# A change to a kernel

A Trainium2 kernel in raw Bass. Each change is traced through the code before it is run; then its result is given, and at the end why.

## The inputs

From the reference program:

~~~python
D_MODEL = 1024
BATCH = 1
SEQ = 256
DEPTH = 2
N_MIXERS = 2
HEAD_DIM = 64
N_HEADS = D_MODEL // HEAD_DIM
MIX_WIDTH = N_HEADS * HEAD_DIM
N_KV_A = max(1, N_HEADS // 8)
N_KV_B = max(1, N_HEADS // 4)
WINDOW = 128
MOBA_BLOCK = 256
MOBA_TOPK = 3
MOBA_Q_CHUNK = 16
ROPE_THETA = 10000.0
NORM_EPS = 1e-5
NEG = -1e30
N_LAYERS_A = (DEPTH + 1) // 2
N_LAYERS_B = DEPTH // 2
IN_A = 2 * MIX_WIDTH + 2 * N_KV_A * HEAD_DIM
IN_B = 2 * MIX_WIDTH + 2 * N_KV_B * HEAD_DIM
N_ATTN_HEADS = 8
N_KV_HEADS = 2
GQA_GROUP = N_ATTN_HEADS // N_KV_HEADS
ATTN_WIDTH = N_ATTN_HEADS * HEAD_DIM
KV_WIDTH = N_KV_HEADS * HEAD_DIM
ROPE_DIM = HEAD_DIM // 4
ROPE_THETA_2 = 500000.0
DILATED_PATTERNS = ((128, 1), (512, 4), (2048, 16))
ATTN_BLOCK = 128
SSM_HEAD_DIM = 64
SSM_HEADS = 16
SSM_INNER = SSM_HEADS * SSM_HEAD_DIM
SSM_GROUPS = 2
D_STATE = 128
CONV_WIDTH = 4
CHUNK = 128
CONV_CH = SSM_INNER + 2 * SSM_GROUPS * D_STATE
MIX_WIDTH_2 = ATTN_WIDTH + SSM_INNER
Q_END = ATTN_WIDTH
def setup_inputs(seed=0):
    out = dict(first_inputs(seed))
    for name, value in second_inputs(seed + 1).items():
        if name != "x":
            out[name + "_2"] = value
    return out
def setup_inputs(seed=0):
    import zlib
    import numpy as np
    out = dict(_drawn_inputs(seed))
    spreads = {}
    factors = {'norm_g': 4.859,
     'conv_b_2': 4.152,
     'ssm_norm_2': 2.849,
     'norm_ffn_2': 3.151,
     'final_norm_2': 2.86}
    for name, (base, spread) in spreads.items():
        noise = np.random.default_rng([zlib.crc32(name.encode()), seed]).standard_normal(out[name].shape)
        drawn = base * np.exp(spread * noise) if base else spread * noise
        out[name] = __import__('jax').numpy.asarray(drawn.astype(out[name].dtype))
    for name, factor in factors.items():
        out[name] = (out[name] * factor).astype(out[name].dtype)
    return out
~~~

## The kernel

This version passes the check below. Parts that the changes do not touch are left out, as marked.

~~~python
import math
from contextlib import ExitStack
import numpy as np
import concourse.bass as bass
from concourse import mybir
F32 = mybir.dt.float32
F32R = mybir.dt.float32r
BF16 = mybir.dt.bfloat16
I32 = mybir.dt.int32
ALU = mybir.AluOpType
ACT = mybir.ActivationFunctionType
AXX = mybir.AxisListType.X
S, D, P = 256, 1024, 128
M = S // P
KD = D // P
HD = 64
NEG = -1e30
BIG = 3e38
EPS = 1e-5
# ... lines 20 to 27 left out
SH = 16
NCT = CONV // P
# ... lines 30 to 39 left out
BY_VECTOR = (2,)
FLIP_BY_SCALAR = (1, 2, 4)
QC = 3 * P
C_ID, C_U, C_CT = 0, P, 2 * P
# ... lines 44 to 52 stand in the diff
    delta = [t + P * q - u - P * k for q, k in tiles]
    c = np.zeros((P, C_ALL), np.float32)
    c[:, C_ID:C_ID + P] = np.eye(P)
    c[:, C_U:C_U + P] = t <= u
    mult = [(d >= 0) * ((d <= 128).astype(np.float32) + (d % 4 == 0) + (d % 16 == 0)) for d in delta]
    for i, x in enumerate(mult):
        log = np.log(np.maximum(x, 1).astype(np.float64)) / SCALE
        c[:, C_CT + i * P:C_CT + (i + 1) * P] = np.where(x > 0, log, NEG)
    inv = np.float32(10000.0) ** (-np.arange(0, HD, 2, dtype=np.float32) / np.float32(HD))
    for m in range(M):
        ang = (np.arange(P, dtype=np.float32) + P * m)[:, None] * inv[None, :]
        cos, sin = np.cos(ang), np.sin(ang)
        c[:, C_COS + m * HD:C_COS + (m + 1) * HD] = np.concatenate([cos, cos], 1)
        c[:, C_SIN + m * HD:C_SIN + (m + 1) * HD] = np.concatenate([-sin, sin], 1)
    c[:, C_INV:C_INV + 8] = np.float32(500000.0) ** (-np.arange(0, 16, 2, dtype=np.float32) / np.float32(16))
    seen = (
        [(d >= 0) & (d < 128) for d in delta],
        [d >= 0 for d in delta],
    )
    for n, per in enumerate(seen):
# ... lines 73 to 79 stand in the diff
class Step:
    def __init__(self, kind, i, *, loads=None, outs=None, needs=None, first=None, last=None, size=None,
                 buf=None, before=None, src=None, dst=None, k0=None, m=None, n=None, u=None, g=None, j=None,
                 t=None, q=None, bank=None, banks=None, obank=None, block=None, gain=None, added=None,
                 of=None, what=None, rstd=None, att=None, head=None, pair=None, half=None, p=None, pv=None,
                 oev=None, den=None, es=None, z=None, nkv=None, dt=None, kind_of=None, ev=None, rope=None,
                 layer=None, conv=None, soft=None, sums=None, xback=None, bback=None, state=None,
                 decay=None, mg=None):
        self.kind, self.i, self.due, self.low_later = kind, i, None, False
        self.loads, self.outs, self.needs, self.size = loads, outs, needs, size
        self.first, self.last = first, last
        self.buf, self.before, self.src, self.dst, self.k0 = buf, before, src, dst, k0
        self.bank, self.banks, self.obank, self.block = bank, banks, obank, block
        self.m, self.n, self.u, self.g, self.j, self.t, self.q, self.mg = m, n, u, g, j, t, q, mg
        self.gain, self.added, self.of, self.what, self.rstd = gain, added, of, what, rstd
# ... lines 95 to 98 left out
        self.xback, self.bback, self.state, self.decay = xback, bback, state, decay
class Bank:
    def __init__(self, at, before):
        self.at, self.before, self.freed = at, before, None
class Schedule:
    def __init__(self):
        self.steps, self.count, self.blocks, self.banks = [], {}, [], []
        self.parts, self.quarters, self.gains = 0, [], []
        self.soon, self.filled, self.added, self.turned, self.oturned = [], {}, {}, {}, {}
# ... lines 108 to 110 left out
    def step(self, kind, **of):
        s = Step(kind, self.count.get(kind, 0), **of)
        self.count[kind] = s.i + 1
        s.low_later = self.low_later
        self.steps.append(s)
        return s
# ... lines 117 to 133 left out
    def chunk(self, loads, outs, needs, first, last, beside=()):
# ... lines 135 to 147 left out
        for last, (loads, outs, needs) in enumerate(pair):
# ... lines 149 to 174 left out
        b.freed = (s, "vector")
# ... lines 176 to 185 left out
def attention(sc, n):
# ... lines 187 to 192 left out
        b.freed = (o, PARTS[o.kind][0])
# ... lines 194 to 200 left out
    if n < pairs:
        b0, b1 = sc.bank(), sc.bank()
# ... lines 203 to 215 left out
        b.freed = (o, PARTS[o.kind][0])
# ... lines 217 to 228 left out
        sc.last_pv4 = a["pv"][-1]
# ... lines 230 to 240 left out
def add(sc, block, n, m):
    block["evac"][m] = sc.added[n, m] = sc.step("added", n=n, m=m, block=block)
def times_gain(sc, n, m):
    gain = sc.gain_now
    s = sc.quarter("gained", n=n, m=m, gain=gain, added=sc.added.get((n, m)))
    gain["users"].append(s)
    sc.filled[n, m] = s
def turn_x(sc, n, *ms):
    for m in ms or range(M):
        sc.turned[n, m] = sc.turn(sc.filled[n, m], "x", 4 * n, m)
# ... lines 251 to 253 left out
    b.freed = (s, "vector")
    return s
def first_split(sc, of):
    sc.turned[of.n, of.m] = sc.step("first_split", of=of, n=of.n, m=of.m)
def squares(sc, n):
    for m in range(M):
        sc.step("square", n=n, m=m, added=sc.added.get((n, m)))
def factor(sc, what):
    a = sc.step("meansq", what=what, of=sc.count["square"])
    sc.rstd = sc.step("newton", what=what, before=a)
def norm_goes_on(sc, mid):
    def second_half():
        turn_x(sc, 1, 0)
        squares(sc, 0)
    def factors():
        turn_x(sc, 1, 1)
        squares(sc, 1)
        if mid:
            factor(sc, "first")
            normed_residual(sc)
# ... lines 274 to 282 stand in the diff
        s = sc.step("final", m=m, rstd=sc.rstd)
        for n in range(2):
            sc.added[n, m] = s
def project_chunk(sc, w, cols, ks, block, first, last, beside=(), then=()):
# ... lines 287 to 292 left out
def halves(sc, w, cols, a=(), b=(), c=()):
# ... lines 294 to 297 left out
def out_product(sc, w, kt, beside, mid=False):
    sc.low_later = False
# ... lines 300 to 336 left out
        bk.freed = (s, "scalar")
# ... lines 338 to 342 left out
        bk.freed = (s, "scalar")
# ... lines 344 to 354 left out
        b.freed = (s, "vector")
# ... lines 356 to 358 left out
        sc.oturned[half, s.m] = sc.step("split_o", att=a, half=half, m=s.m, of=s)
# ... lines 360 to 364 left out
def mixer_ab(sc, which, w_in, w_out, nkv, mid=False):
# ... lines 366 to 383 left out
        bk.freed = (s, "scalar")
# ... lines 385 to 387 left out
    sc.low_later = True
# ... lines 389 to 397 left out
        sc.gain_now = sc.gain(None)
# ... lines 399 to 407 left out
def hybrid(sc, layer, w, last_gain):
# ... lines 409 to 417 left out
        bk.freed = (s, "vector")
# ... lines 419 to 423 left out
    def back(j):
        b1, b2 = sc.bank(), sc.bank()
        s = sc.step("xback", j=j, banks=(b1, b2), conv=scan["silu", j + 1], sums=scan["sums"])
        b1.freed = b2.freed = (s, "scalar")
        scan["xback", j] = s
# ... lines 429 to 435 stand in the diff
        scan["sums"] = sc.step("sums", bank=bk, before=scan["soft3"])
        bk.freed = (scan["sums"], "vector")
    def decay(g, m, i):
        bk = sc.bank()
        s = sc.step("decay", q=i, mg=(m, g), bank=bk, sums=scan["sums"], bback=scan["bback"])
        bk.freed = (s, "scalar")
        scan["decay", g, m, i] = s
    def state(g):
        bk = sc.bank()
        s = sc.step("state", g=g, bank=bk, xback=scan["xback", g], bback=scan["bback"])
        bk.freed = (s, "scalar")
        scan["state", g] = s
    def scanned(g, m):
        yb = sc.bank()
        for i in range(2):
            last = sc.step("diag", q=i, m=m, g=g, bank=yb, decay=scan["decay", g, m, i], xback=scan["xback", g])
# ... lines 452 to 456 left out
        yb.freed = (y, "vector")
# ... lines 458 to 467 left out
    def turn_y(g, *ms):
        for m in ms or range(M):
            sc.oturned[1 + g, m] = sc.turn(scan["y", g][m], "o", 4 + 4 * g, m)
    def do(f, *x):
        return [lambda: f(*x)]
# ... lines 473 to 480 left out
        before = scan.get(f"soft{n - 1}")
        scan[f"soft{n}"] = sc.step(f"soft{n}", layer=layer, ev=ev, before=before)
    sc.low_later = True
# ... lines 484 to 491 left out
    b = halves(sc, w_in, [(x0, 512)], att(1) + do(sums), do(conv, 0, 0), att(2) + do(conv, 0, 1))
    evac_x(b, 1)
    b = halves(sc, w_in, [(x0 + 512, 512)], do(conv_silu, 0) + att(3), do(conv, 1, 0), att(4) + do(conv, 1, 1))
    evac_x(b, 2)
    scan["gain"] = sc.gain(("ssm_norm", layer))
    b = halves(sc, w_in, [(z0, 512)], do(conv_silu, 1) + att(5) + do(fill_gates, sc, a, 0, None), do(conv, 2, 0) + do(bback),
               do(back, 0) + do(conv, 2, 1))
    scan["z", 0] = evacs(sc, b, "ev_z", j=0, kind_of="h")
    sc.goes_on(do(conv_silu, 2) + do(turn_gates, sc, a, 0))
    b = halves(sc, w_in, [(z0 + 512, 512)], do(decay, 0, 0, 0) + do(decay, 0, 0, 1) + do(state, 0),
               do(back, 1) + do(scanned, 0, 0), do(decay, 0, 1, 0) + do(decay, 0, 1, 1))
    scan["z", 1] = evacs(sc, b, "ev_z", j=1, kind_of="h")
    sc.goes_on(do(scanned, 0, 1) + do(group_norm, 0))
# ... lines 505 to 512 stand in the diff
    hturn = []
    for u in range(NUP):
        b = sc.block(2 * UPW)
# ... lines 516 to 524 left out
        pend.append(sc.quarter("ev_up", u=u, block=b, rstd=sc.rstd))
        b["evac"] = 2 * pend[-1:]
    sc.gain_now = sc.gain(last_gain)
    b0, b1 = sc.block(512), sc.block(512)
    def down(j):
        return ([(2 * D, (w["down"], 0, D, [2 * j, 2 * j + 1]))],
                [(b, 512, [("h", 2 * j + i, i * D + n * 512) for i in range(2)]) for n, b in enumerate((b0, b1))],
# ... lines 532 to 537 left out
    if layer == 0:
        def first_block_ends():
            for m in range(M):
                add(sc, b0, 0, m)
                times_gain(sc, 0, m)
# ... lines 543 to 551 stand in the diff
            add(sc, (b0, b1)[n], n, m)
            sc.step("square", n=n, m=m, added=sc.added[n, m])
        def scaled(n, m):
            return sc.step("scaled", n=n, m=m, gain=sc.gain_now)
        def first_rows_end():
# ... lines 557 to 560 left out
            ms.append(sc.step("meansq", what="out", m=0, of=sc.count["square"]))
        ms = []
        sc.two_chunks(ends, True, [first_rows_end], ())
        rs = sc.step("newton", what="out", m=0, before=ms[0])
        sc.step("result", m=0, rstd=rs)
# ... lines 566 to 571 left out
        rs = sc.step("newton", what="out", m=1, before=ms[1])
        sc.step("result", m=1, rstd=rs, before=first, added=second)
def build_schedule(w):
    sc = Schedule()
    bk = sc.bank()
    s = sc.step("columns", bank=bk)
    bk.freed = (s, "vector")
# ... lines 579 to 582 left out
    first = first_turn(sc, 0, 1)
    sc.step("piece")
    sc.step("piece")
    first_split(sc, first)
# ... lines 587 to 592 stand in the diff
        squares(sc, 0)
    sc.soon += [second, lambda: (squares(sc, 1), factor(sc, "h"))]
    sc.gain_now = sc.gain(("norm_g", 1))
    mixer_ab(sc, "a", w["in_a"], w["out0"], 2)
    mixer_ab(sc, "b", w["in_b"], w["out1"], 4, True)
    hybrid(sc, 0, w["h"][0], ("norm_mix", 1))
    hybrid(sc, 1, w["h"][1], ("final", 0))
# ... lines 600 to 606 stand in the diff
        return {("chunk", 0): [], ("rest", 0): [(2, 0)],
                ("chunk", 1): [(2, 1), (3, 0)], ("rest", 1): [(3, 1)]}[s.kind, s.i]
    return [(s.i + AHEAD, 0 if s.kind == "chunk" else 1)]
def half_of(c, half):
# ... lines 611 to 617 stand in the diff
    "scores": ("tensor", "vector", "scalar"), "flip": ("tensor", "vector"), "pv": ("tensor",),
    "flip4": ("tensor", "vector"), "scalar_flip4": ("tensor", "scalar"), "pv4": ("tensor",),
    "oev4": ("scalar",), "vector_oev4": ("vector",), "oev": ("scalar",), "vector_oev": ("vector",), "sink": ("vector", "scalar"), "den": ("vector",), "gate": ("gpsimd",),
# ... lines 621 to 627 stand in the diff
}
def build(nc, t):
    def w3(ap):
# ... lines 631 to 634 left out
    sc = build_schedule(w)
    chunks = [s for s in sc.steps if s.kind == "chunk"]
# ... lines 637 to 639 left out
    def at(name, shape, dt, where=None):
        size = math.prod(shape[1:]) * (2 if dt == BF16 else 4)
        size = -(-size // 32) * 32
        if where is None:
            where = place[0]
            place[0] += size
        else:
            at.end = max(at.end, where + size)
        return nc.alloc_sbuf_tensor_at(name, shape, dt, offset=where), where + size
    def keep(name, shape, dt=F32):
        return at(name, shape, dt)[0]
    at.end = 0
    h = keep("h", [P, M, D])
    xT = [keep("xT_hi", [P, KD, S], F32R), keep("xT_lo", [P, KD, S], F32R)]
    oT = [keep("oT_hi", [P, 12, S], F32R), keep("oT_lo", [P, 12, S], F32R)]
# ... lines 655 to 658 left out
    raw = [keep(f"raw{i}", [P, CH]) for i in range(RAW)]
    hi = [keep(f"hi{i}", [P, CH], F32R) for i in range(SPLIT)]
    lo = [keep(f"lo{i}", [P, CH], F32R) for i in range(SPLIT)]
# ... lines 662 to 670 stand in the diff
    rms = keep("rms", [P, 3, M])
    rmy = keep("rmy", [P, 3, 4])
    newt = keep("newt", [P, 3, 2])
    power = keep("power", [P, 2])
    posi = keep("posi", [P, M], I32)
    posf = keep("posf", [P, M])
    trig = keep("trig", [P, M, 2, 16])
    sinks = keep("sinks", [P, 2, 16])
    small = keep("small", [P, 2, 3, 16])
    taps = keep("taps", [P, 10 * NCT])
    convw = taps[:, 0:8 * NCT].rearrange("p (l t c) -> p l t c", l=2, t=4)
    convb = taps[:, 8 * NCT:10 * NCT].rearrange("p (l c) -> p l c", l=2)
    shift = keep("shift", [P, 16, M])
    esink = keep("esink", [P, 16, M])
    dens = keep("dens", [P, 8, M])
    totals = keep("totals", [P, 16, M])
    ident, upper = cst[:, C_ID:C_ID + P], cst[:, C_U:C_U + P]
# ... lines 688 to 700 left out
    def plan(tag, hybrid_):
        b = {}
        p = [base]
        def put(name, shape, dt=F32, where=None):
            x, e = at(f"{tag}_{name}", shape, dt, p[0] if where is None else where)
            b[name + "_at"] = (p[0] if where is None else where)
            if where is None:
                p[0] = e
            b[name] = x
            return e
# ... lines 711 to 735 left out
        if hybrid_:
            e = put("cb", [P, M, 2, P], where=q_at)
            put("bt", [P, 2, P], where=e)
            put("xin", [P, M, 512])
            put("st", [P, SSM], where=b["xin_at"])
            put("cT", [P, NCT, S])
            e = put("E0", [P, 4, P], where=b["prob0_at"])
            e = put("E1", [P, 4, P], where=e)
            put("MT0", [P, 4, P], where=e)
            e = put("xgd", [P, SSM], where=b["kT_at"])
            put("MT1", [P, 4, P], where=e)
            put("da", [P, 3, M * SH], where=b["z_at"])
            put("rest", [P, P], where=b["rot2_at"])
            put("xs", [P, M, SSM])
            for i in range(2):
                put(f"acc{i}", [P, 2, S], where=b["xs_at"] + 4 * (512 + i * SSM))
            put("xg", [P, M, SSM])
            for name in ("dtr", "dt", "sa", "sb", "sc", "sd"):
                put(name, [P, M, SH])
            put("ncs", [P, M, SH])
            put("dif", [P, SH])
            put("dec", [P, SH])
            put("ecs", [P, SH])
        return b
    A, Hb = plan("attn", False), plan("hyb", True)
    stage, e = at("mask_stage", [P, C_ALL - C_KEEP], F32, A["pool_rot2_at"] + 2048)
# ... lines 762 to 765 left out
    mid_rows = [at(f"mid_row{i}", [P, D], F32, A["q_at"] + 4 * D * i)[0] for i in range(2)]
    assert max(place[0], at.end) <= 229344, (place[0], at.end)
    psum = [nc.alloc_psum_tensor(f"bank{i}", [P, 512], F32) for i in range(8)]
    sem = {}
    for kind, who in PARTS.items():
# ... lines 771 to 792 left out
    def ended(eng, step, who):
        eng.wait_ge(sem[step.kind, who], step.i + 1)
# ... lines 795 to 803 left out
    def link(eng, who, ins):
        links[who] += 1
        ins.then_inc(chain[who], 1)
        eng.wait_ge(chain[who], links[who])
# ... lines 808 to 824 left out
    def spread(ap, shape):
        return ap.broadcast_to(shape)
# ... lines 827 to 834 left out
    def _(sp):
        with nc.allow_non_contiguous_dma("small rows and weights by columns"):
# ... lines 837 to 873 left out
            sp.dma_start(h[:, :, 512:D], x[:, :, 512:D]).then_inc(x_in, 16)
# ... lines 875 to 886 left out
            sp.dma_start(t["out"][0, P:S, 512:D], result[:, 1, 512:D]).then_inc(out_done[0], 16)
            sp.wait_ge(out_done[0], 48)
    @blk.tensor
    def _(pe):
# ... lines 891 to 897 left out
        for s in sc.steps:
# ... lines 899 to 954 left out
            elif s.kind == "taps":
                pe.wait_ge(small_in, 16 * NSMALL)
                n = 10 * NCT
                nc.tensor.transpose(freed(pe, s.bank)[:, 0:n], taps_in[0:n, :], cst[0:n, C_ID:C_ID + n])\
                  .then_inc(sem["taps", "tensor"], 1)
# ... lines 960 to 977 left out
            elif s.kind == "scores":
# ... lines 979 to 986 left out
                both = (bank, freed(pe, s.pair.bank))
# ... lines 988 to 1061 left out
            elif s.kind == "bback":
# ... lines 1063 to 1073 left out
                last.then_inc(sem["bback", "tensor"], 1)
            elif s.kind == "xback":
                ended(pe, s.conv, "scalar")
                for m in range(M):
                    bank = freed(pe, s.banks[m])
                    for i in range(4):
                        last = transpose(bank[:, i * P:(i + 1) * P], Hb["cT"][:, 4 * s.j + i, m * P:(m + 1) * P])
                last.then_inc(sem["xback", "tensor"], 1)
            elif s.kind == "state":
                ended(pe, s.xback, "gpsimd")
                ended(pe, s.bback, "scalar")
                bank = freed(pe, s.bank)
                nc.tensor.matmul(bank[:, :], Hb["bt"][:, s.g, :], Hb["xgd"][:, s.g * 512:(s.g + 1) * 512],
                                 start=True, stop=True).then_inc(sem["state", "tensor"], 1)
            elif s.kind == "decay":
# ... lines 1089 to 1101 stand in the diff
                ended(pe, s.xback, "gpsimd")
                bank = freed(pe, s.bank) if s.i % 2 == 0 else psum[4 + s.bank.at]
                for i in range(4):
                    hh = 8 * s.g + 4 * (s.q % 2) + i
                    c0 = (4 * (s.q % 2) + i) * HD
                    last = nc.tensor.matmul(bank[:, c0:c0 + HD], Hb[f"MT{s.decay.i % 2}"][:, i, :],
                                            Hb["xg"][:, s.m, hh * HD:(hh + 1) * HD], start=True, stop=True)
                last.then_inc(sem["diag", "tensor"], 1)
            elif s.kind == "off":
                ended(pe, s.state, "scalar")
# ... lines 1112 to 1115 left out
    def _(act):
# ... lines 1117 to 1124 left out
        def done(ins, s):
            ins.then_inc(sem[s.kind, "scalar"], 1)
# ... lines 1127 to 1142 left out
        for s in sc.steps:
# ... lines 1144 to 1154 left out
            elif s.kind == "turn":
                act.wait_ge(sem["turn", "tensor"], s.i + 1)
                bank = psum[4 + s.bank.at]
                if s.dst == "h":
                    out = hT[0][:, s.k0:s.k0 + 2, :].rearrange("p k t -> p (k t)")
                    done(nc.scalar.activation(out, bank[:, :], ACT.Copy), s)
                else:
                    dst = (xT if s.dst == "x" else oT)[0]
                    done(nc.scalar.activation(dst[:, s.k0:s.k0 + 4, s.m * P:(s.m + 1) * P],
                                              bank[:, :].rearrange("p (k t) -> p k t", k=4), ACT.Copy), s)
            elif s.kind == "piece":
                piece(s.i)
            elif s.kind == "first_split":
                ended(act, s.of, "vector")
                done(nc.scalar.activation(xT[0][:, 4 * s.n:4 * s.n + 4, s.m * P:(s.m + 1) * P],
                                          first_x[s.of.i][:, :].rearrange("p (k t) -> p k t", k=4), ACT.Copy), s)
            elif s.kind == "square":
                if s.added is not None:
                    ended(act, s.added, "vector")
# ... lines 1174 to 1179 stand in the diff
                B = Hb if s.dt is not None else A
                rs = rms[:, 1, s.m:s.m + 1]
                kw = s.nkv * HD
                nc.scalar.activation(B["k"][:, s.m, 0:s.nkv, :], bank[:, 0:kw].rearrange("p (g d) -> p g d", d=HD),
                                     ACT.Copy, scale=rs)
                if s.dt is not None:
                    nc.scalar.activation(B["dtr"][:, s.m, :], bank[:, 256:272], ACT.Copy, scale=rs)
                done(nc.scalar.activation(B["v"][:, s.m, 0:s.nkv, :],
                                          bank[:, kw:2 * kw].rearrange("p (g d) -> p g d", d=HD),
                                          ACT.Copy, scale=rs), s)
            elif s.kind == "ev_q":
                ended(act, s.rstd, "vector")
                bank = ready(act, s.block, s.m)
                B = Hb if s.kind_of == "h" else A
                done(nc.scalar.activation(B["q"][:, s.m, s.j * 512:(s.j + 1) * 512], bank[:, :], ACT.Copy,
                                          scale=rms[:, 1, s.m:s.m + 1]), s)
            elif s.kind == "ev_z":
                bank = ready(act, s.block, s.m)
                B = Hb if s.kind_of == "h" else A
                done(nc.scalar.activation(B["z"][:, s.m, s.j * 512:(s.j + 1) * 512], bank[:, :], ACT.Silu,
                                          scale=rms[:, 1, s.m:s.m + 1]), s)
            elif s.kind == "ev_x":
# ... lines 1202 to 1204 left out
                done(nc.scalar.activation(Hb["xin"][:, s.m, :], bank[:, :], ACT.Copy,
                                          scale=rms[:, 1, s.m:s.m + 1]), s)
            elif s.kind == "ev_up":
# ... lines 1208 to 1210 left out
                for m in range(M):
                    bank = ready(act, s.block, m)
                    last = nc.scalar.activation(sil[s.i % 2][:, m, :], bank[:, 0:UPW], ACT.Silu,
                                                scale=rms[:, 1, m:m + 1])
                done(last, s)
            elif s.kind == "result":
# ... lines 1217 to 1219 left out
                for n in range(2 - s.m):
                    c = slice(n * 512, (n + 1) * 512)
                    done(nc.scalar.activation(result[:, s.m, c], scaled[:, s.m, c], ACT.Copy,
                                              scale=rms[:, 1, s.m:s.m + 1]), s)
# ... lines 1224 to 1227 left out
            elif s.kind == "taps":
                act.wait_ge(sem["taps", "tensor"], 1)
# ... lines 1230 to 1241 left out
            elif s.kind == "scores":
# ... lines 1243 to 1252 left out
                nc.scalar.activation(pr[:, 0:P], bank[:, 0:P], ACT.Exp, scale=-1.0, bias=shift[:, hd, 0:1],
                                     accum_out=totals[:, hd, 0:1])
                done(nc.scalar.activation(pr[:, P:QC], bank[:, P:QC], ACT.Exp, scale=-1.0,
                                          bias=shift[:, hd, 1:2], accum_out=totals[:, hd, 1:2]), s)
                if s.i == ALOG_AT:
                    act.wait_ge(small_in, 16 * NSMALL)
                    nc.scalar.activation(small[:, :, 1, :], small[:, :, 1, :], ACT.Exp).then_inc(setup_act, 1)
# ... lines 1260 to 1274 left out
            elif s.kind == "split_o":
                B = Hb if s.att["kind"] == "h" else A
                ended(act, s.of, "vector")
                ks, ms = slice(4 * s.half, 4 * s.half + 4), slice(s.m * P, (s.m + 1) * P)
# ... lines 1279 to 1293 left out
            elif s.kind == "conv":
                if s.i == 0:
                    act.wait_ge(sem["taps", "scalar"], 1)
# ... lines 1297 to 1299 left out
                for i in range(2):
                    ct = 2 * s.u + i + (8 if s.j == 0 else 4 * (s.j - 1))
                    last = nc.scalar.activation(Hb[f"acc{s.u}"][:, i, :], psum[4 + s.bank.at][:, i * S:(i + 1) * S],
                                                ACT.Copy, scale=convw[:, s.layer, 3, ct:ct + 1])
                done(last, s)
            elif s.kind == "conv_silu":
                ended(act, s.conv, "vector")
                for i in range(4):
                    ct = (8 + i) if s.j == 0 else 4 * (s.j - 1) + i
                    last = nc.scalar.activation(Hb["cT"][:, ct, :], Hb[f"acc{i // 2}"][:, i % 2, :], ACT.Silu,
                                                bias=convb[:, s.layer, ct:ct + 1])
# ... lines 1311 to 1318 stand in the diff
                act.wait_ge(sem["xback", "tensor"], s.i + 1)
                for m in range(M):
                    last = nc.scalar.activation(Hb["xs"][:, m, s.j * 512:(s.j + 1) * 512],
                                                psum[4 + s.banks[m].at][:, :], ACT.Copy)
                done(last, s)
            elif s.kind == "state":
                act.wait_ge(sem["state", "tensor"], s.i + 1)
                done(nc.scalar.activation(Hb["st"][:, s.g * 512:(s.g + 1) * 512], psum[4 + s.bank.at][:, :],
                                          ACT.Copy), s)
            elif s.kind == "decay":
                m, g = s.mg
                act.wait_ge(sem["decay", "tensor"], s.i + 1)
                if s.i >= 2:
                    act.wait_ge(sem["decay", "vector"], s.i - 1)
                for i in range(4):
                    hh = 8 * g + 4 * (s.q % 2) + i
                    last = nc.scalar.activation(Hb[f"E{s.i % 2}"][:, i, :], psum[4 + s.bank.at][:, i * P:(i + 1) * P],
                                                ACT.Exp, bias=Hb["ncs"][:, m, hh:hh + 1])
                done(last, s)
            elif s.kind == "join":
                act.wait_ge(sem["join", "vector"], s.i + 1)
                square_sum(Hb["xs"][:, s.m, s.g * 512:(s.g + 1) * 512], rmy[:, 0, 2 * s.g + s.m:2 * s.g + s.m + 1], s)
    @blk.gpsimd
    def _(pool):
        def row(name, layer):
# ... lines 1344 to 1352 left out
        after = {id(sc.gains[g["i"] - 1]["users"][-1]): g for g in sc.gains[1:] if g["src"] is not None}
        for s in sc.steps:
# ... lines 1355 to 1367 left out
            if s.kind == "meansq":
                pool.wait_ge(sem["meansq", "vector"], s.i + 1)
                _, ms, rs, _ = norm_parts(s)
                nc.gpsimd.tensor_tensor(rs, ms, power[:, 0:1] if s.what == "out" else power[:, :], ALU.pow).then_inc(sem["meansq", "gpsimd"], 1)
# ... lines 1372 to 1403 left out
            pool.wait_ge(sem["xback", "scalar"], s.i + 1)
            ended(pool, s.sums, "scalar")
            hs, cols = slice(8 * s.j, 8 * s.j + 8), slice(s.j * 512, (s.j + 1) * 512)
            for m in range(M):
                xs = Hb["xs"][:, m, cols].rearrange("p (s d) -> p s d", d=HD)
# ... lines 1409 to 1413 left out
            nc.gpsimd.tensor_tensor(
                Hb["xgd"][:, cols].rearrange("p (s d) -> p s d", d=HD),
                Hb["xg"][:, 0, cols].rearrange("p (s d) -> p s d", d=HD),
                spread(Hb["dec"][:, hs].unsqueeze(2), [P, 8, HD]), ALU.mult).then_inc(sem["xback", "gpsimd"], 1)
    @blk.vector
    def _(dve):
        tt, ts, stt = nc.vector.tensor_tensor, nc.vector.tensor_scalar, nc.vector.scalar_tensor_tensor
# ... lines 1421 to 1425 left out
        def done(ins, s):
            ins.then_inc(sem[s.kind, "vector"], 1)
# ... lines 1428 to 1439 left out
        def rotate(B, x, m, n, kind):
            if kind == "h":
                cos = spread(trig[:, m, 0, :].unsqueeze(1), [P, n, 16])
                sin = spread(trig[:, m, 1, :].unsqueeze(1), [P, n, 16])
                x, wd, half = x[:, :, 0:16], 16, 8
            else:
                cos = spread(cst[:, C_COS + m * HD:C_COS + (m + 1) * HD].unsqueeze(1), [P, n, HD])
                sin = spread(cst[:, C_SIN + m * HD:C_SIN + (m + 1) * HD].unsqueeze(1), [P, n, HD])
# ... lines 1448 to 1452 left out
            t2 = B["rot2"][:, 0:n * wd].rearrange("p (a d) -> p a d", d=wd)
            return rope(x, cos, sin, t1, t2, half)
        def set_up():
# ... lines 1456 to 1462 stand in the diff
            c1 = 6.28125
            c2 = float(np.float32(two_pi - c1))
            if part == 0:
                dve.wait_ge(small_in, 16 * NSMALL)
                chained(nc.vector.tensor_copy(posf[:, :], posi[:, :]))
                for m in range(M):
                    for f in range(2):
                        last = ts(angle[:, m, f, :], cst[:, C_INV:C_INV + 8], posf[:, m:m + 1], None, ALU.mult)
                chained(last)
            elif part == 1:
                for f in range(2):
                    last = ts(turns[:, :, f, :], angle[:, :, f, :], 1.0 / two_pi, 0.25 * (1 - f), ALU.mult, ALU.add)
                chained(last)
                chained(ts(turns[:, :, :, :], turns[:, :, :, :], 12582912.0, None, ALU.add))
                chained(ts(turns[:, :, :, :], turns[:, :, :, :], 12582912.0, None, ALU.subtract))
# ... lines 1478 to 1480 left out
            else:
                chained(ts(angle[:, :, 0, :], angle[:, :, 0, :], math.pi / 2, None, ALU.add))
                lim = float(np.nextafter(np.float32(math.pi), np.float32(0)))
                ts(angle[:, :, :, :], angle[:, :, :, :], lim, -lim, ALU.min, ALU.max).then_inc(setup_dve, 1)
# ... lines 1485 to 1493 left out
        for s in sc.steps:
# ... lines 1495 to 1531 left out
            elif s.kind == "first_split":
                ended(dve, s, "scalar")
                a, b = (x[:, 4 * s.n:4 * s.n + 4, s.m * P:(s.m + 1) * P] for x in xT)
                done(tt(b, first_x[s.of.i][:, :].rearrange("p (k t) -> p k t", k=4), a.bitcast(F32), ALU.subtract), s)
            elif s.kind == "turn":
                dve.wait_ge(sem["turn", "scalar"], s.i + 1)
                bank = psum[4 + s.bank.at]
                if s.dst == "h":
                    a, b = (x[:, s.k0:s.k0 + 2, :].rearrange("p k t -> p (k t)") for x in hT)
                    done(tt(b, bank[:, :], a.bitcast(F32), ALU.subtract), s)
                else:
                    a, b = (x[:, s.k0:s.k0 + 4, s.m * P:(s.m + 1) * P] for x in (xT if s.dst == "x" else oT))
                    done(tt(b, bank[:, :].rearrange("p (k t) -> p k t", k=4), a.bitcast(F32), ALU.subtract), s)
            elif s.kind == "meansq":
                sq, ms, _, _ = norm_parts(s)
# ... lines 1547 to 1552 stand in the diff
                    if s.before is not None:
                        ended(dve, s.before, "vector")
                        done(stt(ms, q[:, 1, 1:2], 1.0 / D, newt[:, 1, 0:1], ALU.mult, ALU.add), s)
                        continue
                    if s.what == "out":
                        q = q[:, s.m:s.m + 1, :]
                    chained(tt(ms, q[:, :, 0], q[:, :, 1], ALU.add))
                    done(ts(ms, ms, 1.0 / D, EPS, ALU.mult, ALU.add), s)
            elif s.kind == "part_sum":
                dve.wait_ge(sem["square", "scalar"], s.of)
                done(ts(newt[:, 1, 0:1], sumsq[:, 2:3], 1.0 / D, EPS, ALU.mult, ALU.add), s)
            elif s.kind == "newton":
                ended(dve, s.before, "gpsimd")
                _, ms, rs, y = norm_parts(s)
                if s.what == "out":
# ... lines 1568 to 1610 left out
            elif s.kind == "scores":
# ... lines 1612 to 1614 left out
                added = {"a": masks[:, 0:QC], "b": masks[:, QC:2 * QC], "h": log_mult}[a["kind"]]
# ... lines 1616 to 1659 left out
            elif s.kind == "split_o":
                B = Hb if s.att["kind"] == "h" else A
                ended(dve, s, "scalar")
                ks, ms = slice(4 * s.half, 4 * s.half + 4), slice(s.m * P, (s.m + 1) * P)
# ... lines 1664 to 1674 left out
            elif s.kind == "soft3":
# ... lines 1676 to 1678 left out
                ts(same, u, 1.0, None, ALU.is_equal)
                chained(ts(dt, u, 1.0, None, ALU.subtract))
                chained(tt(dt, dt, same, ALU.add))
                chained(tt(l, l, same, ALU.add))
                chained(nc.vector.reciprocal(dt, dt))
                chained(tt(l, l, e, ALU.mult))
                chained(tt(dt, dt, l, ALU.mult))
                chained(tt(dt, dt, Hb["sa"][:, :, :], ALU.add))
                for m in range(M):
                    last = tt(Hb["da"][:, :, SH * m:SH * (m + 1)], spread(Hb["dt"][:, m, :].unsqueeze(1), [P, 3, SH]),
                              spread(small[:, s.layer, 1, :].unsqueeze(1), [P, 3, SH]), ALU.mult)
                done(last, s)
            elif s.kind == "sums":
                dve.wait_ge(sem["sums", "tensor"], s.i + 1)
                bank = psum[4 + s.bank.at]
                chained(ts(Hb["ncs"][:, :, :].rearrange("p m s -> p (m s)"), bank[:, 0:32], -1.0, None, ALU.mult))
                tt(Hb["dif"][:, :], bank[:, 32:48], Hb["ncs"][:, 0, :], ALU.add)
                copy, left, by_head = nc.vector.tensor_copy, Hb["rest"], bank[0:96, 64:64 + P]
                chained(copy(csum[0:96, :], by_head))
                chained(tt(left[0:96, :], by_head, csum[0:96, :], ALU.subtract))
                copy(csum[32:64, :], left[32:64, :])
                chained(copy(csum[64:96, :], left[64:96, :]))
                chained(tt(left[64:96, :], left[64:96, :], csum[64:96, :], ALU.subtract))
                done(copy(csum[64:96, :], left[64:96, :]), s)
            elif s.kind == "conv":
                dve.wait_ge(sem["conv", "scalar"], s.i + 1)
                cw, bank = convw[:, s.layer, :, :], psum[4 + s.bank.at]
                for tap in range(1, 4):
                    for i in range(2):
# ... lines 1708 to 1711 left out
                        ins = stt(acc[:, tap:S], x[:, 0:S - tap], cw[:, 3 - tap, ct:ct + 1], acc[:, tap:S],
                                  ALU.mult, ALU.add)
                        if tap < 3 or i == 0:
                            ins.then_inc(chain["vector"], 1)
                            links["vector"] += 1
                        else:
# ... lines 1718 to 1729 stand in the diff
                c = slice(s.g * 512, (s.g + 1) * 512)
                y = Hb["xs"][:, s.m, c]
                chained(tt(y, psum[4 + s.bank.at][:, :], y, ALU.add))
                if s.obank is not None:
                    t_ = Hb["rot1"][:, :]
                    chained(tt(t_.rearrange("p (s d) -> p s d", d=HD),
                               psum[4 + s.obank.at][:, :].rearrange("p (s d) -> p s d", d=HD),
                               spread(Hb["ecs"][:, 8 * s.g:8 * s.g + 8].unsqueeze(2), [P, 8, HD]), ALU.mult))
                    chained(tt(y, y, t_, ALU.add))
                ended(dve, s.z, "scalar")
                done(tt(y, y, Hb["z"][:, s.m, c], ALU.mult), s)
            elif s.kind == "ynorm":
                ended(dve, s.rstd, "vector")
# ... lines 1743 to 1766 left out
def kernel(**inputs):
# ... lines 1768 to 1777 left out
    t["cst"] = nc.dram_tensor("in_cst", c.shape, F32, kind="ExternalInput").ap()
# ... lines 1779 to 1782 left out
~~~

## The check

Each version is built for the chip and then run in the instruction-level simulator with its race detector on. The run must end, and the outputs must be finite and agree with the reference within bounds. A version can fail by a data race, a semaphore race, a deadlock, NaN or inf, wrong values, a read of memory that it has not written, or a refusal by the build. The simulator fills memory that was never written with NaN and refuses most reads of bytes that still belong to an earlier tile. The race detector takes semaphore waits and drains, with what follows from them, as order. Queue order serves between TensorE's matmuls and transposes, except in the row-tile case below; on another engine it does not order a compute instruction's write after an earlier compute instruction's read, whatever the distance. It also counts as data races, when nothing orders them, two engines on one PSUM bank and 32-partition quadrant, reads included; two matmuls from different row tiles of one tiling mode into one bank and quadrant; and two Pool instructions in which different Q7 cores both read or both write the same 16 partitions, the cores being counted from each operand's start partition. A wait on an engine's compute instruction covers its earlier compute instructions. Most reads of SBUF or PSUM bytes last written under another tensor's name are refused, padding included.

## Change 1, to the kernel above

~~~diff
--- before.py
+++ after.py
@@ -44,9 +44,9 @@
 C_COS, C_SIN, C_INV = C_CT + QC, C_CT + QC + 2 * HD, C_CT + QC + 4 * HD
 C_KEEP = C_INV + 8
 C_MASK = C_KEEP
-C_SEL = C_MASK + 2 * QC + P
+C_SEL = C_MASK + 2 * QC
 C_ALL = C_SEL + 32
-M_SCAN, M_SEL = 2 * QC, 2 * QC + P
+M_SEL = 2 * QC
 def constants():
     t, u = np.arange(P)[:, None], np.arange(P)[None, :]
     tiles = ((0, 0), (1, 0), (1, 1))
@@ -73,7 +73,6 @@
         for i, x in enumerate(per):
             at = C_MASK + n * QC + i * P
             c[:, at:at + P] = np.where(x, 0.0, NEG)
-    c[:, C_MASK + 2 * QC:C_SEL] = np.where(t > u, NEG, 0.0)
     for part in range(3):
         c[32 * part:32 * part + 32, C_SEL:] = np.eye(32)
     return c
@@ -274,9 +273,10 @@
         else:
             factor(sc, "h")
     def second_factor():
-        squares(sc, 0)
-        squares(sc, 1)
-        factor(sc, "both")
+        for m in range(M):
+            sc.step("row_square", m=m, added=sc.added[0, m])
+        a = sc.step("meansq", what="both", before=sc.steps[-1])
+        sc.rstd = sc.step("newton", what="both", before=a)
     sc.soon += [second_half, factors] + [second_factor] * mid
 def normed_residual(sc):
     for m in range(M):
@@ -429,7 +429,7 @@
     def bback():
         b1, b2 = sc.bank(), sc.bank()
         s = sc.step("bback", banks=(b1, b2), conv=scan["silu", 0])
-        b1.freed = b2.freed = (s, "scalar")
+        b1.freed, b2.freed = (s, "vector"), (s, "scalar")
         scan["bback"] = s
     def sums():
         bk = sc.bank()
@@ -505,8 +505,8 @@
     def next_gain():
         sc.gain_now = sc.gain(("norm_ffn", layer))
     out_product(sc, w["out"], 12, {
-        0: (do(decay, 1, 1, 0) + do(state, 1), do(decay, 1, 1, 1)),
-        1: (do(turn_y, 0, 0) + do(scanned, 1, 1), do(turn_y, 0, 1) + do(decay, 1, 0, 0) + do(decay, 1, 0, 1)),
+        0: (do(decay, 1, 1, 0) + do(decay, 1, 1, 1) + do(state, 1), ()),
+        1: (do(turn_y, 0, 0) + do(scanned, 1, 1) + do(decay, 1, 0, 0), do(turn_y, 0, 1) + do(decay, 1, 0, 1)),
         2: (do(scanned, 1, 0) + do(group_norm, 1) + do(next_gain), ()),
         3: (do(turn_y, 1, 0), do(turn_y, 1, 1))})
     pend = []
@@ -543,9 +543,9 @@
         sc.two_chunks(ends, False, [first_block_ends], [lambda: turn_x(sc, 0, 0)])
         add(sc, b1, 1, 0)
         turn_x(sc, 0, 1)
+        times_gain(sc, 1, 0)
         add(sc, b1, 1, 1)
-        for m in range(M):
-            times_gain(sc, 1, m)
+        times_gain(sc, 1, 1)
         norm_goes_on(sc, False)
     else:
         def summed(n, m):
@@ -587,6 +587,7 @@
     sc.step("begin")
     def second():
         first = [first_turn(sc, 1, m) for m in range(M)]
+        sc.step("second_weights")
         first_split(sc, first[0])
         sc.step("second_weights")
         first_split(sc, first[1])
@@ -600,7 +601,7 @@
     return sc
 def due(s):
     if s.kind == "second_weights":
-        return [(1, 0), (1, 1)]
+        return [(1, s.i)]
     if s.due is not None:
         return s.due
     if s.i < 2:
@@ -611,7 +612,7 @@
     return slice(half * c.size // 2, (half + 1) * c.size // 2)
 PARTS = {
     "chunk": ("tensor", "scalar", "vector", "gpsimd"), "columns": ("tensor", "vector"), "first_turn": ("tensor", "vector"), "first_split": ("scalar", "vector"), "gained": ("vector",), "turn": ("tensor", "scalar", "vector"),
-    "taps": ("tensor", "scalar"), "mid_gain": ("vector",), "square": ("scalar",), "meansq": ("vector", "gpsimd"), "newton": ("vector",), "added": ("vector",),
+    "taps": ("tensor", "scalar"), "mid_gain": ("vector",), "square": ("scalar",), "row_square": ("scalar",), "meansq": ("vector", "gpsimd"), "newton": ("vector",), "added": ("vector",),
     "ev_kv": ("scalar",), "ev_q": ("scalar",), "ev_z": ("scalar",), "ev_x": ("scalar",),
     "ev_up": ("scalar", "vector"), "rope_k": ("vector",), "rope_q": ("vector",),
     "turn_k": ("tensor", "scalar"), "turn_q": ("tensor", "scalar"),
@@ -621,7 +622,7 @@
     "turn_gate": ("tensor", "vector"), "split_o": ("scalar", "vector"), "pool_rope": ("gpsimd",),
     "soft1": ("vector", "scalar"), "soft2": ("vector", "scalar"), "soft3": ("vector",),
     "sums": ("tensor", "vector", "scalar"), "conv": ("tensor", "scalar", "vector"), "conv_silu": ("scalar",),
-    "bback": ("tensor", "scalar"), "xback": ("tensor", "scalar", "gpsimd"), "state": ("tensor", "scalar"),
+    "bback": ("tensor", "scalar", "vector"), "xback": ("tensor", "scalar", "gpsimd"), "state": ("tensor", "scalar"),
     "decay": ("tensor", "scalar", "vector"), "diag": ("tensor",), "off": ("tensor",),
     "join": ("vector", "scalar"), "ynorm": ("vector",), "final": ("vector",), "scaled": ("vector",), "part_sum": ("vector",),
     "result": ("vector", "scalar"),
@@ -662,9 +663,8 @@
     quarter = [keep(f"quarter{i}", [P, 512]) for i in range(2)]
     gains = keep("gains", [P, D])
     cst = keep("cst", [P, C_KEEP])
-    masks = keep("masks", [P, 2 * QC + P + 32], BF16)
+    masks = keep("masks", [P, 2 * QC + 32], BF16)
     csum = keep("csum", [P, P], BF16)
-    identb = keep("identb", [P, P], BF16)
     ones = keep("ones", [P, P])
     junk = keep("junk", [P, 512], BF16)
     sumsq = keep("sumsq", [P, 4])
@@ -1089,13 +1089,11 @@
                 m, g = s.mg
                 ended(pe, s.sums, "scalar")
                 bank = freed(pe, s.bank)
-                nc.tensor.matmul(bank[:, :], identb[:, :],
-                                 spread(masks[:, M_SCAN:M_SCAN + P].unsqueeze(1), [P, 4, P]), start=True, stop=False)
                 for i in range(4):
                     hh = 8 * g + 4 * (s.q % 2) + i
                     seg = bank[:, i * P:(i + 1) * P]
                     pick = masks[0:96, M_SEL + SH * m + hh:M_SEL + SH * m + hh + 1]
-                    last = nc.tensor.matmul(seg, spread(pick, [96, P]), csum[0:96, :], start=False, stop=i == 3)
+                    last = nc.tensor.matmul(seg, spread(pick, [96, P]), csum[0:96, :], start=True, stop=True)
                 last.then_inc(sem["decay", "tensor"], 1)
             elif s.kind == "diag":
                 ended(pe, s.decay, "vector")
@@ -1174,6 +1172,10 @@
                 else:
                     act.wait_ge(x_in if s.n else x_first[s.m], 16)
                 square_sum(h[:, s.m, s.n * 512:(s.n + 1) * 512], sumsq[:, 2 * s.m + s.n:2 * s.m + s.n + 1], s)
+            elif s.kind == "row_square":
+                ended(act, s.added, "vector")
+                done(nc.scalar.activation(Hb["xs"][:, s.m, :], h[:, s.m, :], ACT.Square,
+                                          accum_out=sumsq[:, s.m:s.m + 1]), s)
             elif s.kind == "ev_kv":
                 ended(act, s.rstd, "vector")
                 bank = ready(act, s.block, s.m)
@@ -1311,8 +1313,6 @@
                 done(last, s)
             elif s.kind == "bback":
                 act.wait_ge(sem["bback", "tensor"], s.i + 1)
-                nc.scalar.activation(Hb["cb"][:, :, :, :].rearrange("p m g l -> p (m g l)"),
-                                     psum[4 + s.banks[0].at][:, :], ACT.Copy)
                 done(nc.scalar.activation(Hb["bt"][:, :, :].rearrange("p g n -> p (g n)"),
                                           psum[4 + s.banks[1].at][:, 0:2 * P], ACT.Copy), s)
             elif s.kind == "xback":
@@ -1456,7 +1456,6 @@
             dve.wait_ge(masks_in, 16)
             dve.wait_ge(sinks_in, 16)
             ts(sinks[:, 1, :], sinks[:, 0, :], -1.0, None, ALU.mult)
-            nc.vector.tensor_copy(identb[:, :], ident)
             chained(nc.vector.tensor_copy(masks[:, :], stage[:, :]))
         def angles(part):
             two_pi = 2 * math.pi
@@ -1547,6 +1546,9 @@
                 if s.what == "y":
                     dve.wait_ge(sem["join", "scalar"], s.of)
                     done(ts(ms, sq, 1.0 / 512, EPS, ALU.mult, ALU.add), s)
+                elif s.what == "both":
+                    ended(dve, s.before, "scalar")
+                    done(ts(ms, sumsq[:, 0:M], 1.0 / D, EPS, ALU.mult, ALU.add), s)
                 else:
                     dve.wait_ge(sem["square", "scalar"], s.of)
                     q = sumsq[:, :].rearrange("p (m n) -> p m n", n=2)
@@ -1718,12 +1720,17 @@
                             done(ins, s)
             elif s.kind == "decay":
                 m, g = s.mg
-                ended(dve, s.bback, "scalar")
+                ended(dve, s.bback, "vector")
                 dve.wait_ge(sem["decay", "scalar"], s.i + 1)
                 if s.i >= 2:
                     dve.wait_ge(sem["diag", "tensor"], s.i - 1)
-                done(tt(Hb[f"MT{s.i % 2}"][:, :, :], Hb[f"E{s.i % 2}"][:, :, :],
-                        spread(Hb["cb"][:, m, g, :].unsqueeze(1), [P, 4, P]), ALU.mult), s)
+                done(stt(Hb[f"MT{s.i % 2}"][:, :, :], Hb[f"E{s.i % 2}"][:, :, :], BIG,
+                         spread(Hb["cb"][:, m, g, :].unsqueeze(1), [P, 4, P]), ALU.min, ALU.mult), s)
+            elif s.kind == "bback":
+                dve.wait_ge(sem["bback", "tensor"], s.i + 1)
+                done(tt(Hb["cb"][:, :, :, :].rearrange("p m g l -> p (m g) l"),
+                        psum[4 + s.banks[0].at][:, :].rearrange("p (a l) -> p a l", l=P),
+                        spread(upper.unsqueeze(1), [P, 4, P]), ALU.mult), s)
             elif s.kind == "join":
                 ended(dve, s.last, "tensor")
                 ended(dve, s.xback, "gpsimd")
~~~

### Trace

1. Hunks in order.
 - Constants: C_SEL loses P, M_SCAN goes, M_SEL = 2*QC = 768. The causal NEG block is no longer built.
 - `second_factor`: two new steps "row_square", then "meansq"/"newton" with what="both".
 - `bback`: b1 is freed by vector, b2 by scalar.
 - `out_product` beside-lists: decays and state(1) move.
 - Layer 0 end: times_gain(1,0) comes before add(1,1).
 - `second()`: two "second_weights" steps, with `due` returning one half each.
 - PARTS: row_square/scalar and bback/vector semaphores.
 - SBUF: masks become 800 columns, identb goes.
 - PE decay: no identb matmul, start=True on each segment.
 - ACT: row_square writes Hb["xs"] and sumsq; the cb copy goes.
 - DVE: identb copy goes; meansq "both"; decay becomes an stt with min BIG; new bback branch writes cb.

2. Constants. C_ALL - C_KEEP = 2*384 + 32 = 800. `stage` has that width and `masks` is `[P, 2 * QC + 32]` = 800, so `tensor_copy(masks[:, :], stage[:, :])` matches. The selector eye sits at masks[768:800]. The largest pick is M_SEL + 16*1 + 15 = 799, in bounds. Masks "a" 0:384 and "b" 384:768 do not move. Space falls by 256 + 256 bytes, so no sum is needed. Does any unseen line still name M_SCAN or identb? The printed uses are all removed; left-out lines cannot be judged.

3. PE decay. Four matmuls write columns i*128..i*128+127 of one bank, each start=True. By the Trainium skill's PSUM page a first matmul clears the bank's has_written bits but not its data, and then overwrites its own columns. No segment receives a second matmul, so cleared bits harm nothing. All use rows 0:96, hence one row tile. The increment is on the last one, and TensorE matmuls complete in order. Bank wait `freed(pe, s.bank)` is kept.

4. Masking moved to cb. The old mask put NEG where t > u, with t the partition. Upper is `t <= u`, so upper is 1 exactly where the old mask was 0. The bank layout (m g l) is multiplied by upper spread over 4. Result: cb is 0 where t > u, and E there is exp(a positive sum), possibly +inf. Does inf*0 give NaN? `stt(..., E, BIG, cb, ALU.min, ALU.mult)` takes min(E, 3e38) first, finite in fp32, then times 0 gives 0. Kept entries have exponents near or below 0, so min leaves them alone. The PSUM sum is finite, so no NaN enters. An inf may stand in E itself; only this stt reads E in the printed code. The check text demands finite outputs, and E is not one. A small risk remains if intermediates are policed.

5. stt form: the kernel's own `stt(ms, q, 1.0 / D, newt, ALU.mult, ALU.add)` shows (out, in0, scalar, in1, op0, op1), the same as here. Both inputs are SBUF tensors starting at partition 0. In bback `tt` has one PSUM input and one SBUF input, legal for VectorE. cst's upper lies in the kept part, loaded at the start.

6. bback ordering. DVE waits `sem["bback","tensor"]` >= i+1, the increment on PE's last transpose, and reads banks[0]. ACT reads banks[1]. The banks differ, so no collision. The next PE user of banks[0] waits on the vector part, of banks[1] on the scalar part; both semaphores exist through PARTS. Readers: DVE decay waits `ended(dve, s.bback, "vector")`; PE state reads bt and keeps the scalar wait.

7. cb overlays q. Is the DVE write after every q access? Queries are turned by PE before bback on the same queue, and the wait on PE's bback increment covers PE's earlier transposes. PE's turn_q depends on the rotations, which read q. ev_q precedes the rotations, and PE also waited for the ACT conv_silu. In layer 1 ev_q overwrites cb after newton, a DVE result later than the layer 0 decays. Closed.

8. Decay order. Decays by index in layer 0: 0,1 = (g0,m0); 2,3 = (g0,m1); 4,5 = (g1,m1); 6,7 = (g1,m0). Diags follow in the same pairs. Decay 4 on DVE needs diag tensor >= 3 and decay 5 needs 4: scanned(0,1) stands in goes_on, before the out product. Decay 6 needs diag >= 5, issued in scanned(1,1), which now stands just before it. Decay 7 needs diag >= 6, the same scan. In layer 1 indices begin at 8, with the same parity. MT and E slots i%2 still match diag's `MT{s.decay.i % 2}`. state(1) needs xback 1, from an earlier chunk. Every wait points to an earlier step, so no cycle appears. Each decay bank's freed is set before another step allocates.

9. row_square. `sc.added[0, m]` is the "final" step, which the assignment sets for both n; the wait is on vector. The input h[:, m, :] is the full row of 1024, and xs[:, m, :] is `[P, M, SSM]` with SSM = 1024, as slices of 512 for two groups confirm. The accumulator goes to sumsq[:, m]. Old readers of sumsq: meansq "first", on DVE before its newton and final, so the wait on final orders them. meansq "both" reads sumsq[:, 0:2] after `ended(dve, s.before, "scalar")`, where before is row_square m=1; the value is 2, both rows.

10. Does xs cover live attention bytes? Final exists only after mixer b's output is summed, squared and normed, which needs all attention reads to have ended. The exception is `mid_rows`, at A's q_at, which final m=1 may read while row_square m=0 writes xs[:, 0]. The rows span 2*4096 bytes at q_at. In the hybrid plan cb sits at q_at, and xs is put after xin and cT, a separate advancing place. The common lines 711 to 735 that fix both addresses are left out, so disjointness is likely but not provable. Later, conv writes acc inside xs: ACT work there follows newton "both", which follows row_square. Bytes read under acc or xs are rewritten under those names first.

11. meansq "both" goes through `norm_parts(s)` as before. `of` is now None; the vector branch no longer uses it. The pool pow and newton still wait on the meansq semaphores. The square count loses four entries, but every later `of` is taken from sc.count["square"], so the thresholds follow.

12. Layer 0 end. Quarter order stays (0,0),(0,1),(1,0),(1,1). Gained (1,0) reuses the slot of (0,0), whose turn is already a step; (1,1) reuses that of (0,1), turned one step earlier. Gained (1,0) reads h right after its add; first_block_ends already runs add and times_gain back to back, with `added` passed, so adjacency is not a new form. users[-1] remains (1,1).

13. second_weights. Steps i=0 and i=1 give (1,0) then (1,1), each half once, in the old order. Half 0 now precedes first_split(first[0]), still within `second`. The halves need weight data and a slot, not x. No dependency on a later step appears.

14. Weighing. The riskiest new accesses are the row_square write into xs, whose address cannot be fully checked, and the unbounded exp, which the min with BIG before the multiply closes. Bank and buffer waits were renamed together with the engine that does the work. No printed line yields a fault, so the forecast is a pass, with residual doubt on overlap and on an inf in E.

Verdict before the run: it passes the check (chance of passing: 77 in 100).

### Result

The version produced NaN or inf.

~~~text
NonfiniteError: dt.float32@bank7_set+256:[[512, 128], [1, 128]]_acted has 2898 nonfinite elements, 17.68798828125%
~~~

## Trying a fix

Step 4 found it: an inf stands in E. The message's +256 and 128 by 128 are segment i = 2 of a decay bank; 2898 of its 16384 exponentials overflow. The check refuses that activation's output, before `BIG` acts. The positive exponents must be bounded before `ACT.Exp`.

~~~diff
--- before.py
+++ after.py
@@ -438,4 +438,5 @@
     def decay(g, m, i):
         bk = sc.bank()
+        sc.step("clamp", q=i, mg=(m, g), bank=bk)
         s = sc.step("decay", q=i, mg=(m, g), bank=bk, sums=scan["sums"], bback=scan["bback"])
         bk.freed = (s, "scalar")
@@ -624,5 +625,5 @@
     "sums": ("tensor", "vector", "scalar"), "conv": ("tensor", "scalar", "vector"), "conv_silu": ("scalar",),
     "bback": ("tensor", "scalar", "vector"), "xback": ("tensor", "scalar", "gpsimd"), "state": ("tensor", "scalar"),
-    "decay": ("tensor", "scalar", "vector"), "diag": ("tensor",), "off": ("tensor",),
+    "clamp": ("vector",), "decay": ("tensor", "scalar", "vector"), "diag": ("tensor",), "off": ("tensor",),
     "join": ("vector", "scalar"), "ynorm": ("vector",), "final": ("vector",), "scaled": ("vector",), "part_sum": ("vector",),
     "result": ("vector", "scalar"),
@@ -1327,13 +1328,7 @@
                                           ACT.Copy), s)
             elif s.kind == "decay":
-                m, g = s.mg
-                act.wait_ge(sem["decay", "tensor"], s.i + 1)
-                if s.i >= 2:
-                    act.wait_ge(sem["decay", "vector"], s.i - 1)
-                for i in range(4):
-                    hh = 8 * g + 4 * (s.q % 2) + i
-                    last = nc.scalar.activation(Hb[f"E{s.i % 2}"][:, i, :], psum[4 + s.bank.at][:, i * P:(i + 1) * P],
-                                                ACT.Exp, bias=Hb["ncs"][:, m, hh:hh + 1])
-                done(last, s)
+                act.wait_ge(sem["clamp", "vector"], s.i + 1)
+                e = Hb[f"E{s.i % 2}"][:, :, :]
+                done(nc.scalar.activation(e, e, ACT.Exp), s)
             elif s.kind == "join":
                 act.wait_ge(sem["join", "vector"], s.i + 1)
@@ -1719,4 +1714,14 @@
                         else:
                             done(ins, s)
+            elif s.kind == "clamp":
+                m, g = s.mg
+                dve.wait_ge(sem["decay", "tensor"], s.i + 1)
+                if s.i >= 2:
+                    dve.wait_ge(sem["decay", "vector"], s.i - 1)
+                hh = 8 * g + 4 * (s.q % 2)
+                e = Hb[f"E{s.i % 2}"][:, :, :]
+                chained(tt(e, psum[4 + s.bank.at][:, :].rearrange("p (a l) -> p a l", l=P),
+                           spread(Hb["ncs"][:, m, hh:hh + 4].unsqueeze(2), [P, 4, P]), ALU.add))
+                done(ts(e, e, 0.0, None, ALU.min), s)
             elif s.kind == "decay":
                 m, g = s.mg
~~~

Every exponent reaches `ACT.Exp` at most 0, so E stays at most 1, and cb still zeroes the masked half. Clamp and decay share one index; the scalar end still covers the bank's last read, and the vector wait covers the E slot's reuse. Risks are one more semaphore, E's first write now by VectorE over likely attention bytes, and a second fault, such as row_square over mid_rows, that the early stop may have hidden. Chance of passing: 77 in 100.

The patched version passed the check.

The patched version passed the check, though it was not run on a chip. The patch cures the overflow: every argument of the decay step's `ACT.Exp` is at most 0. The removal of the identb matmul and the masking in `cb` stay. It gives up the direct path from PSUM to ScalarE: VectorE now adds and clamps first, and ScalarE waits for it. `BIG` in the decay `stt` no longer has work to do. The single run does not prove each wait. Part of the attention code and of the address plan is left out, so the order of VectorE's first write to `E0` and `E1` after the earlier uses of those bytes rests on the simulator run and not on printed lines.

## Why change 1 failed

The rule comes from the check's list of outcomes: NaN or inf fails a version, and the run shows that this holds for an intermediate too. Before the change, the identb matmul added NEG to the entries with t > u inside PSUM, so `Exp` gave 0 there whatever the difference of running sums was.

On a chip (not run) the code bounds the harm: min(inf, 3e38) is finite, and times 0 is 0. The ScalarE page gives +Inf for exp of +Inf and no value for a large finite input; inf or a large finite value is equally harmless. Only the checker objects.

The trace in hindsight. Step 4 reached the cause and then discounted it. Its sentence "The check text demands finite outputs, and E is not one." was too narrow a reading: the check also lists "NaN or inf" as a failure of its own, beside wrong values, without limiting it to outputs. Step 4 kept only "a small risk" and never sized the sum. The removed NEG term had kept exp from seeing positive differences, accumulated over up to 127 positions.

Step 14 repeated the slip by saying that the min with BIG "closes" the unbounded exp, while leaving residual doubt on an inf in E. Its "No printed line yields a fault" is false: the decay's `ACT.Exp`, without the NEG term before it, does. Step 12 misplaces two steps, without bearing on the result: `turn_x(sc, 0, 1)` stands between `add(sc, b1, 1, 0)` and `times_gain(sc, 1, 0)`, and two calls, `times_gain(sc, 1, 0)` and `add(sc, b1, 1, 1)`, stand between that turn and `times_gain(sc, 1, 1)`. The doubt in step 10 about `xs` and `mid_rows` was left open; the patched version keeps that access, and it passed in the simulator.

To carry over. When a causal mask moves from before an exp to a multiply after it, work out the exp's argument on the masked side. A clamp in the next instruction does not help where the check rejects inf in intermediates.
